# A change to a kernel

A Trainium2 kernel in Tile. Each change is traced through the code before it is run; then its result is given, and at the end why.

## The inputs

From the reference program:

~~~python
D_MODEL = 1024
BATCH = 1
SEQ = 512
DEPTH = 2
CTX_LEN = 256
GRID_W = 64
N_HEADS = 16
N_KV_HEADS = 4
HEAD_DIM = 64
GROUP = N_HEADS // N_KV_HEADS
WINDOW = 128
BLOCK = 128
ROPE_BASE = 10000.0
ROPE_AXIS_DIM = HEAD_DIM // 2
GLA_HEADS = 4
GLA_DK = (D_MODEL // 2) // GLA_HEADS
GLA_DV = D_MODEL // GLA_HEADS
GLA_RANK = 16
GLA_NORMALIZER = 16.0
GLA_CHUNK = 64
D_FF = 4 * D_MODEL
N_MOD = 6
EPS = 1e-6
ATT_Q = N_HEADS * HEAD_DIM
ATT_KV = N_KV_HEADS * HEAD_DIM
GLA_K = GLA_HEADS * GLA_DK
GLA_V = GLA_HEADS * GLA_DV
IN_SIZES = (ATT_Q, ATT_KV, ATT_KV, GLA_K, GLA_K, GLA_V, GLA_V, 2 * GLA_RANK, D_MODEL, D_MODEL)
D_IN = ATT_Q + 2 * ATT_KV + 2 * GLA_K + 2 * GLA_V + 2 * GLA_RANK + 2 * D_MODEL
kernel_name = "hybrid_gqa_gla_prefix_dit"
NEG = -1e30
_drawn_inputs = setup_inputs
def setup_inputs(seed: int = 0) -> dict:
    key = jax.random.key(seed)
    ks = jax.random.split(key, 20)
    nrm = lambda k, shape, s: jax.random.normal(k, shape, dtype=jnp.float32) * s
    D = D_MODEL
    return {
        "x": nrm(ks[0], (BATCH, SEQ, D), 1.0),
        "c": nrm(ks[1], (BATCH, D), 1.0),
        "ctx": nrm(ks[2], (BATCH, CTX_LEN, D), 1.0),
        "c_ctx": nrm(ks[3], (D,), 1.0),
        "w_mod": nrm(ks[4], (DEPTH, D, N_MOD * D), 0.5 * D ** -0.5),
        "b_mod": nrm(ks[5], (DEPTH, N_MOD * D), 0.02),
        "g_norm1": 1.0 + nrm(ks[6], (DEPTH, D), 0.1),
        "w_in": nrm(ks[7], (DEPTH, D, D_IN), D ** -0.5),
        "q_gain": 1.0 + nrm(ks[8], (DEPTH, HEAD_DIM), 0.1),
        "k_gain": 1.0 + nrm(ks[9], (DEPTH, HEAD_DIM), 0.1),
        "sink": nrm(ks[10], (DEPTH, N_HEADS), 0.5),
        "w_decay": nrm(ks[11], (DEPTH, 2, GLA_RANK, GLA_K), GLA_RANK ** -0.5),
        "b_decay": nrm(ks[12], (DEPTH, 2, GLA_K), 0.5),
        "gla_gain": 1.0 + nrm(ks[13], (DEPTH, GLA_DV), 0.1),
        "w_branch_attn": nrm(ks[14], (DEPTH, ATT_Q, D), ATT_Q ** -0.5),
        "w_branch_gla": nrm(ks[15], (DEPTH, GLA_V, D), GLA_V ** -0.5),
        "w_out": nrm(ks[16], (DEPTH, D, D), D ** -0.5),
        "g_norm2": 1.0 + nrm(ks[17], (DEPTH, D), 0.1),
        "w_ff1": nrm(ks[18], (DEPTH, D, D_FF), D ** -0.5),
        "w_ff2": nrm(ks[19], (DEPTH, D_FF, D), D_FF ** -0.5),
    }
def setup_inputs(seed=0):
    import zlib
    import numpy as np
    out = dict(_drawn_inputs(seed))
    spreads = {}
    factors = {'q_gain': 8.0, 'k_gain': 8.0, 'sink': 8.0, 'gla_gain': 3.615}
    for name, (base, spread) in spreads.items():
        noise = np.random.default_rng([zlib.crc32(name.encode()), seed]).standard_normal(out[name].shape)
        drawn = base * np.exp(spread * noise) if base else spread * noise
        out[name] = jnp.asarray(drawn.astype(out[name].dtype))
    for name, factor in factors.items():
        out[name] = (out[name] * factor).astype(out[name].dtype)
    return out
~~~

## The kernel

This version passes the check below. Parts that the changes do not touch are left out, as marked.

~~~python
import math
from contextlib import ExitStack
import numpy as np
import concourse.bass as bass
from concourse import mybir
F32 = mybir.dt.float32
F32R = mybir.dt.float32r
I32 = mybir.dt.int32
U32 = mybir.dt.uint32
ALU = mybir.AluOpType
ACTF = mybir.ActivationFunctionType
AX = mybir.AxisListType.X
PSUM = bass.MemoryType.PSUM
DRAM = bass.MemoryType.DRAM
D = 1024
KD = D // 128
SEQ = 512
CTX = 256
DEPTH = 2
HD = 64
NKV = 4
GH = 4
DV = 256
DFF = 4096
CH = 512
EPS = 1e-6
NEG = -1e30
O_Q, O_K, O_V, O_GQ, O_GK, O_GV, O_GR, O_GA, O_SA, O_SB = np.cumsum(
    [0, 1024, 256, 256, 512, 512, 1024, 1024, 32, 1024]).tolist()
TOK = SEQ + CTX
class Stream:
    def __init__(self, t, off, col):
        self.T, self.off, self.col = t, off, col
        self.tiles = list(range(off // 128, (off + t) // 128))
LAT = Stream(SEQ, 0, 0)
CTXS = Stream(CTX, SEQ, 1)
class Pair:
    def __init__(self, hi, lo):
        self.hi, self.lo = hi, lo
class Net:
    def __init__(self, tc, io, es):
        self.tc, self.nc, self.io = tc, tc.nc, io
        ent = es.enter_context
        self.cp = ent(tc.tile_pool(name="const", bufs=1))
        self.wp = ent(tc.tile_pool(name="w", bufs=3))
        self.tp = ent(tc.tile_pool(name="t2", bufs=6))
        self.yp = ent(tc.tile_pool(name="y", bufs=2))
        self.pp = ent(tc.tile_pool(name="ps", bufs=1, space=PSUM))
        self.dp = ent(tc.tile_pool(name="dr", bufs=1, space=DRAM))
        self.flip = 0
        self.bg = None
        self.beat = 0
    def tick(self, every=2):
        self.beat += 1
        if self.bg is not None and self.beat % every == 0:
            next(self.bg, None)
    def finish_bg(self):
        for _ in self.bg or ():
            pass
        self.bg = None
    def act(self, out, in_, func, **kw):
        return self.nc.scalar.activation(out=out, in_=in_, func=func, **kw)
    def sub(self, out, a, b, eng=None):
        (eng or self.nc.vector).tensor_tensor(out=out, in0=a, in1=b, op=ALU.subtract)
    def mul(self, out, a, b, eng=None):
        (eng or self.nc.vector).tensor_tensor(out=out, in0=a, in1=b, op=ALU.mult)
    def add(self, out, a, b, eng=None):
        (eng or self.nc.vector).tensor_tensor(out=out, in0=a, in1=b, op=ALU.add)
    def copy(self, out, in_, eng):
        if eng is self.nc.scalar:
            self.act(out, in_, ACTF.Copy)
        else:
            eng.tensor_copy(out=out, in_=in_)
    def either(self):
        self.flip ^= 1
        return self.nc.scalar if self.flip else self.nc.vector
    def wide(self, shape, dt, name):
        return self.yp.tile(shape, dt, name=name, tag="wide")
    def t2(self, shape, name, dt=F32):
        return self.tp.tile(shape, dt, name=name, tag="t2")
    def mm(self):
        return self.pp.tile([128, 512], F32, name="mm", tag="mm", bufs=3)
    def pt(self):
        return self.pp.tile([128, 512], F32, name="pt", tag="pt", bufs=3)
    def pair(self, pool, shape, name, bufs=1):
        t = pool.tile([128, 2, *shape], F32R, name=name, tag=name, bufs=bufs)
        return Pair(t[:, 0], t[:, 1])
    def split(self, dst, src, idx, lo_eng=None):
        h, l = dst.hi[idx], dst.lo[idx]
        self.act(h, src, ACTF.Copy)
        self.sub(l, src, h.bitcast(F32), lo_eng)
    def unit(self, loads, shape=(4, 256), lo_eng=None, part=None):
        raw = self.wp.tile([128, *shape], F32, name="raw", tag="raw")
        hi = self.wp.tile([128, *shape], F32R, name="whi", tag="whi")
        lo = self.wp.tile([128, *shape], F32R, name="wlo", tag="wlo")
        loads(raw)
        idx = (slice(None), slice(None), part or slice(None))
        self.act(hi[idx], raw[idx], ACTF.Copy)
        self.sub(lo[idx], raw[idx], hi[idx].bitcast(F32), lo_eng)
        return Pair(hi, lo)
    def panel(self, w, c0, rows=(0, D), lo_eng=None):
        us = []
        for r in range(rows[0], rows[1], 512):
            src = w[r:r + 512, c0:c0 + 256].rearrange("(k p) c -> p k c", p=128)
            us.append(self.unit(lambda t: self.nc.sync.dma_start(out=t, in_=src), lo_eng=lo_eng))
        return us
    def fm(self, ps, us, f, X, n, t0=0):
        nc = self.nc
        ks = [(u, k) for u in us for k in range(u.hi.shape[1])]
        for i, (u, k) in enumerate(ks):
            wh, wl = u.hi[:, k, f * 128:(f + 1) * 128], u.lo[:, k, f * 128:(f + 1) * 128]
            xh, xl = X.hi[:, i, t0:t0 + n], X.lo[:, i, t0:t0 + n]
            nc.tensor.matmul(ps[:, :n], lhsT=wh, rhs=xh, start=(i == 0), stop=False)
            nc.tensor.matmul(ps[:, :n], lhsT=wh, rhs=xl, start=False, stop=False)
            nc.tensor.matmul(ps[:, :n], lhsT=wl, rhs=xh, start=False, stop=(i == len(ks) - 1))
    def tm(self, ps, us, X, t):
        nc = self.nc
        sl = slice(t * 128, (t + 1) * 128)
        total = 4 * len(us)
        for i in range(total):
            u, k = us[i // 4], i % 4
            xh, xl = X.hi[:, i, sl], X.lo[:, i, sl]
            nc.tensor.matmul(ps, lhsT=xh, rhs=u.hi[:, k], start=(i == 0), stop=False)
            nc.tensor.matmul(ps, lhsT=xh, rhs=u.lo[:, k], start=False, stop=False)
            nc.tensor.matmul(ps, lhsT=xl, rhs=u.hi[:, k], start=False, stop=(i == total - 1))
    def setup(self):
        self.nc.scalar.preload_act_table_set("natural_log_exp_and_others")
        nc, cp, io = self.nc, self.cp, self.io
        self.ident = cp.tile([128, 128], F32, name="ident")
        nc.sync.dma_start(out=self.ident, in_=io["cst_ident"])
        self.ones = cp.tile([128, 128], F32, name="ones")
        nc.gpsimd.memset(self.ones, 1.0 / D)
        self.eps = cp.tile([128, 1], F32, name="eps")
        nc.gpsimd.memset(self.eps, EPS)
        self.one_row = cp.tile([1, 128], F32, name="one_row")
        nc.gpsimd.memset(self.one_row, 1.0)
        self.mrows = cp.tile([128, 256], F32, name="mrows")
        nc.gpsimd.memset(self.mrows, 0.0)
        self.xd = self.dp.tile([128, KD, TOK], F32, name="xd")
        rows = cp.tile([16, 128], F32, name="crows")
        nc.sync.dma_start(out=rows[0:8], in_=io["c"].rearrange("o (k p) -> (o k) p", p=128))
        nc.sync.dma_start(out=rows[8:16], in_=io["c_ctx"].rearrange("(k p) -> k p", p=128))
        ps = self.pt()
        nc.tensor.transpose(ps[:, 0:16], rows, self.ident[0:16, 0:16])
        ccol = cp.tile([128, 16], F32, name="ccol")
        self.copy(ccol, ps[:, 0:16], nc.vector)
        e = cp.tile([128, 16], F32, name="cexp")
        self.act(e, ccol, ACTF.Exp, scale=-1.0)
        nc.vector.tensor_scalar_add(e, e, 1.0)
        r = cp.tile([128, 16], F32, name="crec")
        nc.vector.reciprocal(out=r, in_=e)
        self.cs = cp.tile([128, KD, 2], F32, name="cs")
        self.mul(self.cs.rearrange("p k s -> p s k"), ccol.rearrange("p (s k) -> p s k", s=2),
                 r.rearrange("p (s k) -> p s k", s=2))
    def load_x(self, pool, x):
        nc, io = self.nc, self.io
        for st, src in ((CTXS, io["ctx"]), (LAT, io["x"])):
            for i, t in enumerate(st.tiles):
                xin = pool.tile([128, D], F32, name="xin", tag="xin", bufs=3)
                nc.sync.dma_start(out=xin, in_=src[0, i * 128:(i + 1) * 128, :])
                for h in range(2):
                    ps = self.pt()
                    for k in range(4):
                        kk = h * 4 + k
                        nc.tensor.transpose(ps[:, k * 128:(k + 1) * 128], xin[:, kk * 128:(kk + 1) * 128], self.ident)
                    self.copy(x[:, h * 4:h * 4 + 4, t * 128:(t + 1) * 128], ps.rearrange("p (k t) -> p k t", k=4),
                              self.either())
    def layer_small(self, l):
        nc, cp, io = self.nc, self.cp, self.io
        rows = cp.tile([74, 128], F32, name="lrows", tag="lrows")
        at = {}
        n = 0
        for nm, ap in (("b_mod", io["b_mod"][l]), ("g1", io["g_norm1"][l]), ("g2", io["g_norm2"][l]),
                       ("bd0", io["b_decay"][l, 0]), ("bd1", io["b_decay"][l, 1]), ("gg", io["gla_gain"][l])):
            k = ap.shape[0] // 128
            nc.sync.dma_start(out=rows[n:n + k], in_=ap.rearrange("(k p) -> k p", p=128))
            at[nm] = (n, n + k)
            n += k
        ps = self.pt()
        nc.tensor.transpose(ps[:, 0:74], rows, self.ident[0:74, 0:74])
        col = cp.tile([128, 74], F32, name="lcol", tag="lcol", bufs=2)
        self.copy(col, ps[:, 0:74], nc.vector)
        self.col = {nm: col[:, a:b] for nm, (a, b) in at.items()}
        self.mod = cp.tile([128, 6, KD, 2], F32, name="mod", tag="mod", bufs=2)
        self.A = {}
        row = cp.tile([1, 144], F32, name="brow", tag="brow")
        nc.sync.dma_start(out=row[:, 0:64], in_=io["q_gain"][l:l + 1])
        nc.sync.dma_start(out=row[:, 64:128], in_=io["k_gain"][l:l + 1])
        nc.sync.dma_start(out=row[:, 128:144], in_=io["sink"][l:l + 1])
        ps = self.pt()
        nc.tensor.matmul(ps[:, 0:144], lhsT=self.one_row, rhs=row, start=True, stop=True)
        self.gains = cp.tile([128, 2, HD], F32, name="gains", tag="gains", bufs=2)
        self.act(self.gains[:, 0], ps[:, 0:64], ACTF.Copy, scale=HD ** -0.5)
        self.copy(self.gains[:, 1], ps[:, 64:128], nc.vector)
        self.sink = cp.tile([128, 16], F32, name="sink", tag="sink", bufs=2)
        self.copy(self.sink, ps[:, 128:144], nc.vector)
        self.nsink = cp.tile([128, 16], F32, name="nsink", tag="nsink", bufs=2)
        nc.vector.tensor_scalar_mul(self.nsink, self.sink, -1.0)
    def mod_group(self, l, m):
        nc = self.nc
        ps = self.pp.tile([128, 1024], F32, name="S", tag="S")
        for kt in range(KD):
            raw = self.wp.tile([128, D], F32, name="raw", tag="raw")
            nc.sync.dma_start(out=raw, in_=self.io["w_mod"][l, kt * 128:(kt + 1) * 128, m * D:(m + 1) * D])
            for j in range(4):
                nc.tensor.matmul(ps[32 * j:32 * j + 2, 0:256], lhsT=self.cs[:, kt], rhs=raw[:, j * 256:(j + 1) * 256],
                                 start=(kt == 0), stop=(kt == KD - 1))
            if kt < KD - 1:
                yield
        for j in range(4):
            self.copy(self.mrows[32 * j:32 * j + 2], ps[32 * j:32 * j + 2, 0:256], self.either())
        p2 = self.pt()
        for b in range(2):
            nc.tensor.transpose(p2[:, b * 128:(b + 1) * 128], self.mrows[:, b * 128:(b + 1) * 128], self.ident)
        self.add(self.mod[:, m].rearrange("p (j b) s -> p j b s", b=2),
                 p2[:, 0:256].rearrange("p (b j q) -> p j b q", b=2, q=32)[:, :, :, 0:2],
                 self.col["b_mod"][:, m * 8:(m + 1) * 8].rearrange("p (j b o) -> p j b o", b=2, o=1)
                 .to_broadcast([128, 4, 2, 2]))
        if m in (1, 4):
            g = self.col["g1" if m == 1 else "g2"]
            a = self.cp.tile([128, KD, 2], F32, name=f"A{m}", tag=f"A{m}", bufs=2)
            nc.vector.scalar_tensor_tensor(out=a, in0=self.mod[:, m], scalar=1.0,
                                           in1=g.rearrange("p (k o) -> p k o", o=1).to_broadcast([128, KD, 2]),
                                           op0=ALU.add, op1=ALU.mult)
            self.A[1 if m == 1 else 2] = a
        yield
    def norm(self, x, t0, n, which, H):
        nc = self.nc
        tt = slice(t0, t0 + n)
        c = int(t0 >= SEQ)
        A, sh = self.A[which], self.mod[:, 0 if which == 1 else 3]
        acc = self.t2([128, n], "acc")
        for k in range(KD):
            if k == 0:
                self.act(acc, x[:, 0, tt], ACTF.Square)
            else:
                sq = self.t2([128, n], "sq")
                self.act(sq, x[:, k, tt], ACTF.Square)
                self.add(acc, acc, sq)
        ps = self.pt()
        nc.tensor.matmul(ps[:, :n], lhsT=self.ones, rhs=acc, start=True, stop=True)
        rs = self.t2([128, n], "rs")
        self.act(rs, ps[:, :n], ACTF.Ln, bias=self.eps)
        self.act(rs, rs, ACTF.Exp, scale=-0.5)
        for k in range(KD):
            xr = self.t2([128, n], "xr")
            self.mul(xr, x[:, k, tt], rs)
            s, b = A[:, k, c:c + 1], sh[:, k, c:c + 1]
            self.act(H.hi[:, k, tt], xr, ACTF.Identity, scale=s, bias=b)
            nc.vector.tensor_scalar(out=xr, in0=xr, scalar1=s, scalar2=b, op0=ALU.mult, op1=ALU.add)
            self.sub(H.lo[:, k, tt], xr, H.hi[:, k, tt].bitcast(F32), nc.gpsimd if k % 2 else None)
    def attn_consts(self, pool, l):
        nc = self.nc
        self.mask = pool.tile([128, 7, 128], F32, name="mask", bufs=1)
        nc.sync.dma_start(out=self.mask, in_=self.io["cst_mask"])
        rope = self.t2([128, SEQ // 128, 2, HD], "rope")
        nc.sync.dma_start(out=rope, in_=self.io["cst_rope"])
        self.rt = pool.tile([128, 2, SEQ // 128, 2, HD], F32, name="rt", bufs=1)
        for q in range(2):
            g = self.gains[:, q].rearrange("p (o d) -> p o d", o=1).to_broadcast([128, 2 * (SEQ // 128), HD])
            self.mul(self.rt[:, q].rearrange("p t s d -> p (t s) d"), rope.rearrange("p t s d -> p (t s) d"), g, nc.gpsimd)
    def qk_norm(self, pool, ps, q, t):
        nc = self.nc
        p4 = ps[:, 0:256].rearrange("p (h d) -> p h d", d=HD)
        sq = pool.tile([128, 256], F32, name="sq", tag="sq", bufs=1)
        self.act(sq, ps[:, 0:256], ACTF.Square)
        ss = pool.tile([128, 4], F32, name="ss", tag="ss", bufs=2)
# ... lines 268 to 270 left out
        xn = pool.tile([128, 4, HD], F32, name="xn", tag="xn", bufs=2)
        self.mul(xn, p4, ss.rearrange("p (h o) -> p h o", o=1).to_broadcast([128, 4, HD]))
        r = pool.tile([128, 4, HD], F32, name="r", tag="r", bufs=2)
# ... lines 274 to 279 left out
        u = pool.tile([128, 4, HD], F32, name="u", tag="u", bufs=1)
# ... lines 281 to 285 left out
        return r
    def keys(self, pool, H, w, kT, v):
        nc = self.nc
        us = self.panel(w, O_K)
        order = CTXS.tiles + LAT.tiles
        for t in order:
            ps = self.mm()
            self.tm(ps[:, 0:256], us, H, t)
            r = self.qk_norm(pool, ps, 1, t)
            kd = [self.t2([128, NKV, 2, HD], "kd", F32R) for _ in range(2)]
            rb = r.rearrange("p h (o d) -> p h o d", o=1).to_broadcast([128, NKV, 2, HD])
            self.act(kd[0], rb, ACTF.Copy)
            self.sub(kd[1], rb, kd[0].bitcast(F32))
            for s in range(2):
                pt = self.pt()
                for g in range(NKV):
                    nc.tensor.transpose(pt[:, g * 128:(g + 1) * 128],
                                        kd[s][:, g].rearrange("p o d -> p (o d)").bitcast(F32), self.ident)
                self.copy(kT[:, :, s, t * 128:(t + 1) * 128], pt.rearrange("p (g t) -> p g t", g=NKV), self.either())
        us = self.panel(w, O_V)
        for t in order:
            ps = self.mm()
            self.tm(ps[:, 0:256], us, H, t)
            self.copy(v[:, t], ps[:, 0:256], self.either())
    def queries(self, pool, H, us, t):
        nc = self.nc
        ps = self.mm()
        self.tm(ps[:, 0:256], us, H, t)
        r = self.qk_norm(pool, ps, 0, t)
        qh = pool.tile([128, 4, 2, HD], F32R, name="qh", tag="qh", bufs=2)
# ... lines 316 to 321 left out
        qT = pool.tile([128, 4, 128], F32R, name="qT", tag="qT", bufs=2)
        self.copy(qT, pt.rearrange("p (h t) -> p h t", h=4), nc.scalar)
        return qT
    def local(self, t):
        return [b for b in range(t - 1, t + 2) if 0 <= b < SEQ // 128] if t < SEQ // 128 else []
    def scores(self, pool, qT, g, t, kT):
        nc = self.nc
        sm = pool.tile([128, 4], F32, name="rmax", tag="rmax", bufs=2)
        nm = pool.tile([128, 4], F32, name="nm", tag="nm", bufs=2)
        den = pool.tile([128, 4], F32, name="den", tag="den", bufs=2)
        es = pool.tile([128, 4], F32, name="es", tag="es", bufs=2)
        near = self.local(t)
        nl = 128 * len(near)
        nk = CTX + nl
        ps_ = []
        if not near:
            S = self.pp.tile([128, 4, CTX], F32, name="S", tag="S")
            for h in range(4):
                for s in range(2):
                    nc.tensor.matmul(S[:, h], lhsT=qT[:, h], rhs=kT[:, g, s, SEQ:TOK], start=(s == 0), stop=(s == 1))
            nc.vector.tensor_reduce(out=sm, in_=S, axis=AX, op=ALU.max)
        else:
            m0 = 1 if t == 0 else 3 if t == SEQ // 128 - 1 else 0
            mask = self.mask[:, m0:m0 + nk // 128].rearrange("p a b -> p (a b)")
            l0, c0, s0 = (512, 256, 256) if m0 == 3 else (512 - nl, 512, 512 - nl)
        for h in range(4):
            p = pool.tile([128, 640], F32, name="p", tag="p", bufs=7)
            ps_.append(p)
            if near:
                S = self.pp.tile([128, 1024], F32, name="S", tag="S")
                for s in range(2):
                    nc.tensor.matmul(S[:, l0:l0 + nl], lhsT=qT[:, h], rhs=kT[:, g, s, near[0] * 128:near[0] * 128 + nl],
                                     start=(s == 0), stop=(s == 1))
                for s in range(2):
                    nc.tensor.matmul(S[:, c0:c0 + CTX], lhsT=qT[:, h], rhs=kT[:, g, s, SEQ:TOK],
                                     start=(s == 0), stop=(s == 1))
                nc.vector.tensor_tensor_reduce(out=p[:, :nk], in0=S[:, s0:s0 + nk], in1=mask, scale=1.0, scalar=-3e38,
                                               op0=ALU.add, op1=ALU.max, accum_out=sm[:, h:h + 1])
        hs = slice(g * 4, g * 4 + 4)
        nc.vector.scalar_tensor_tensor(out=nm, in0=sm, scalar=-1.0, in1=self.nsink[:, hs], op0=ALU.mult, op1=ALU.min)
        for h in range(4):
            src = ps_[h][:, :nk] if near else S[:, h]
            self.act(ps_[h][:, :nk], src, ACTF.Exp, bias=nm[:, h:h + 1], accum_out=den[:, h:h + 1])
        self.add(es, self.sink[:, hs], nm)
        self.act(es, es, ACTF.Exp)
        self.add(den, den, es)
        nc.vector.reciprocal(out=den, in_=den)
        for h in range(4):
            nc.vector.tensor_scalar_mul(ps_[h][:, :nk], ps_[h][:, :nk], den[:, h:h + 1])
        return ps_
    def values(self, pool, ps_, g, t, v, A):
        nc = self.nc
        ctx = CTXS.tiles
        keys = ctx + self.local(t) if t == SEQ // 128 - 1 else self.local(t) + ctx
        po = self.pt()
        for i, b in enumerate(keys):
            pt = self.pt()
            for h in range(4):
                nc.tensor.transpose(pt[:, h * 128:(h + 1) * 128], ps_[h][:, i * 128:(i + 1) * 128], self.ident)
            pT = self.t2([128, 512], "pT")
            self.copy(pT, pt, self.either())
            for s in range(2):
                nc.tensor.matmul(po[s * 64:(s + 1) * 64, 0:256], lhsT=v[:, b, g * HD:(g + 1) * HD],
                                 rhs=pT[:, s * 256:(s + 1) * 256], start=(i == 0), stop=(i == len(keys) - 1))
        src = po[:, 0:256].rearrange("p (a t) -> p a t", a=2)
        self.split(A, src, (slice(None), slice(None), slice(t * 128, (t + 1) * 128)))
    def attention(self, pool, H, l, kT, v, ya, sts):
        w = self.io["w_in"][l]
        tiles = [t for st in sts for t in st.tiles]
        steps = [(g, t) for g in range(NKV) for t in tiles]
        As, us, qT, ps_ = {}, None, {}, {}
        fills = []
        def start(i):
            nonlocal us
            g, t = steps[i]
            if t == tiles[0]:
                us = self.panel(w, O_Q + g * 256, lo_eng=self.nc.gpsimd)
            qT[i] = self.queries(pool, H, us, t)
        def end(i):
            g, t = steps[i]
            if t == tiles[0]:
                As[g] = self.pair(pool, [2, sts[-1].off + sts[-1].T], "ag", 2)
            self.values(pool, ps_.pop(i), g, t, v, As[g])
            if t == tiles[-1]:
                fills.append(self.branch(self.attn_unit(l, g), As[g], ya, g == 0, sts))
        start(0)
        for i, (g, t) in enumerate(steps):
            if i + 1 < len(steps):
                start(i + 1)
            ps_[i] = self.scores(pool, qT.pop(i), g, t, kT)
            if i:
                end(i - 1)
            for _ in range(2):
                if fills and next(fills[0], self) is self:
                    fills.pop(0)
        end(len(steps) - 1)
        for f in fills:
            for _ in f:
                pass
    def sigmoid(self, out, ps):
        self.act(out, ps, ACTF.Exp, scale=-1.0)
        self.act(out, out, ACTF.Ln, bias=1.0)
        self.act(out, out, ACTF.Exp, scale=-1.0)
    def gate(self, H, l, off, p, sts, use):
        us = self.panel(self.io["w_in"][l], off + p * 256)
        for f in range(2):
            for st in sts:
                ps = self.mm()
                self.fm(ps, us, f, H, st.T, st.off)
                s = self.t2([128, st.T], "sg")
                self.sigmoid(s, ps[:, :st.T])
                use(p * 2 + f, st, s)
            self.tick()
    def attn_unit(self, l, g):
        w = self.io["w_branch_attn"][l, g * 256:(g + 1) * 256].rearrange("(s h d) c -> s d h c", s=2, h=2)
        def make(c):
            def loads(t):
                for s in range(2):
                    self.nc.sync.dma_start(out=t[s * 64:(s + 1) * 64], in_=w[s, :, :, c * 512:(c + 1) * 512])
            return self.unit(loads, shape=(2, 512))
        return make
    def gla_unit(self, l, hd):
        w = self.io["w_branch_gla"][l, hd * 256:(hd + 1) * 256].rearrange("(k p) c -> p k c", p=128)
        def make(c):
            return self.unit(lambda t: self.nc.sync.dma_start(out=t, in_=w[:, :, c * 512:(c + 1) * 512]), shape=(2, 512))
        return make
    def branch(self, make, X, y, first, sts):
        for c in range(2):
            u = make(c)
            for f in range(4):
                j = c * 4 + f
                for st in sts:
                    tt = slice(st.off, st.off + st.T)
                    ps = self.mm()
                    self.fm(ps, [u], f, X, st.T, st.off)
                    if first:
                        self.copy(y[:, j, tt], ps[:, :st.T], self.nc.scalar)
                    else:
                        self.add(y[:, j, tt], ps[:, :st.T], y[:, j, tt])
                self.tick()
                yield
    def project_out(self, Y, l, xn, groups):
        nc = self.nc
        for part in groups:
            for p in range(4):
                us = self.panel(self.io["w_out"][l], p * 256)
                for f in range(2):
                    j = p * 2 + f
                    for t0, n in part:
                        c = int(t0 >= SEQ)
                        xo = self.t2([128, n], "xold")
                        nc.sync.dma_start(out=xo, in_=self.xd[:, j, t0:t0 + n])
                        ps = self.mm()
                        self.fm(ps, us, f, Y, n, t0)
# ... lines 476 to 478 left out
    def gla_consts(self, pool, l):
        nc = self.nc
        self.ml2 = pool.tile([128, 128], F32, name="ml2", bufs=1)
        nc.sync.dma_start(out=self.ml2, in_=self.io["cst_ml2"])
        self.later = pool.tile([128, 128], I32, name="later", bufs=1)
        nc.sync.dma_start(out=self.later, in_=self.io["cst_later"])
        self.reset = pool.tile([128, SEQ], F32, name="reset", bufs=1)
        nc.gpsimd.memset(self.reset, 1.0)
        nc.gpsimd.memset(self.reset.rearrange("p (s t) -> p s t", t=128)[:, :, 0:1], 0.0)
        self.wd = []
        for d in range(2):
            raw = self.t2([128, 512], "wdraw")
            nc.gpsimd.memset(raw, 0.0)
            for b in range(3):
                nc.sync.dma_start(out=raw[32 * b + 16 * d:32 * b + 16 * d + 16], in_=self.io["w_decay"][l, d])
            wd = pool.tile([128, 512], F32R, name=f"wd{d}", bufs=1)
            nc.vector.tensor_copy(out=wd, in_=raw)
            hi = self.t2([128, 512], "wdhi")
            nc.vector.tensor_copy(out=hi[64:96], in_=wd[64:96].bitcast(F32))
            self.sub(wd[64:96], raw[64:96], hi[64:96])
            self.wd.append(wd)
    def gla_low(self, pool, H, l):
        nc = self.nc
        def loads(t):
            src = self.io["w_in"][l][:, O_GA:O_GA + 32].rearrange("(k p) c -> p k c", p=128)
            for r in range(4):
                nc.sync.dma_start(out=t[:, :, r * 32:(r + 1) * 32], in_=src)
        u = self.unit(loads, shape=(8, 128))
        ga = pool.tile([128, TOK], F32R, name="ga", bufs=1)
        for st in (CTXS, LAT):
# ... lines 509 to 516 left out
    def decay(self, st, pool, ga, hd, d):
        nc, T, NT = self.nc, st.T, len(st.tiles)
        ps = self.pt()
        nc.tensor.matmul(ps[:, :T], lhsT=self.wd[d][:, hd * 128:(hd + 1) * 128], rhs=ga[:, st.off:st.off + T],
                         start=True, stop=True)
        b = self.col[f"bd{d}"][:, hd:hd + 1]
        a = self.t2([128, T], "az")
        self.act(a, ps[:, :T], ACTF.Abs, bias=b)
        m = self.t2([128, T], "mz")
        nc.vector.tensor_scalar(out=m, in0=ps[:, :T], scalar1=b, scalar2=0.0, op0=ALU.add, op1=ALU.min)
        self.act(a, a, ACTF.Exp, scale=-1.0)
        self.act(a, a, ACTF.Ln, bias=1.0)
        self.sub(m, m, a)
        pf = self.t2([128, T], "pf")
        src, dst = (m, pf) if d == 0 else (m[:, ::-1], pf[:, ::-1])
        nc.vector.tensor_tensor_scan(out=dst, data0=self.reset[:, :T], data1=src, initial=0.0, op0=ALU.mult, op1=ALU.add)
        p3 = pf.rearrange("p (s t) -> p s t", t=128)
        e1 = pool.tile([128, NT, 1], F32, name="e1", tag=f"e1{d}", bufs=2)
        e2 = pool.tile([128, NT, 1], F32, name="e2", tag=f"e2{d}", bufs=2)
        mid, last = (63, 127) if d == 0 else (64, 0)
        nc.vector.tensor_copy(out=e1, in_=p3[:, :, mid:mid + 1])
        self.sub(p3, p3, e1.to_broadcast([128, NT, 128]))
        self.act(e2, p3[:, :, last:last + 1], ACTF.Exp, scale=1.0 / 16)
        self.act(e1, e1, ACTF.Exp, scale=1.0 / 16)
        ep = self.t2([128, T], "ep")
        en = self.t2([128, T], "en")
        self.act(ep, pf, ACTF.Exp, scale=1.0 / 16)
        self.act(en, pf, ACTF.Exp, scale=-1.0 / 16)
        return ep, en, e1, e2
    def gla_project(self, pool, H, l, hd, sts):
# ... lines 547 to 549 left out
        for u in range(2):
            def loads(t, u=u):
                for j, o in ((0, O_GQ), (1, O_GK)):
                    nc.sync.dma_start(out=t[:, :, j * 128:(j + 1) * 128],
                                      in_=w[u * 512:(u + 1) * 512, o + hd * 128:o + (hd + 1) * 128]
                                      .rearrange("(k p) c -> p k c", p=128))
            us.append(self.unit(loads))
        ks = pool.tile([128, TOK], F32, name="ks", tag="ks", bufs=1)
        qs = pool.tile([128, TOK], F32, name="qs", tag="qs", bufs=1)
        for st in (CTXS, LAT):
            tt = slice(st.off, st.off + st.T)
            ps = self.mm()
            self.fm(ps, us, 1, H, st.T, st.off)
            self.copy(ks[:, tt], ps[:, :st.T], self.either())
            self.tick()
            if st in sts:
                ps = self.mm()
                self.fm(ps, us, 0, H, st.T, st.off)
                self.act(qs[:, tt], ps[:, :st.T], ACTF.Copy, scale=128.0 ** -0.5)
                self.tick()
        us = self.panel(w, O_GV + hd * 256)
        v = pool.tile([128, TOK // 128, DV], F32, name="gv", tag="gv", bufs=1)
        for t in CTXS.tiles + LAT.tiles:
            ps = self.mm()
            self.tm(ps[:, 0:256], us, H, t)
            self.copy(v[:, t], ps[:, 0:256], self.either())
            self.tick()
        return qs, ks, v
    def gla_scan(self, st, pool, ga, hd, qs, ks, v, sfin, full):
        nc, T = self.nc, st.T
        first = st is CTXS
        tt = slice(st.off, st.off + T)
        nm = "c" if first else "l"
        qd, kd, S = [], [], []
        for d in range(2):
            ep, en, e1, e2 = self.decay(st, pool, ga, hd, d)
            if full:
                q = pool.tile([128, T], F32, name="qd", tag=f"qd{nm}{d}", bufs=1)
                self.mul(q, qs[:, tt], ep, nc.gpsimd)
                qd.append(q)
            k = pool.tile([128, T], F32, name="kd", tag=f"kd{nm}{d}", bufs=1)
            self.mul(k, ks[:, tt], en)
            kd.append(k)
            order = list(range(len(st.tiles)))[::1 if d == 0 else -1]
            states = {}
            prev = None
            for i, s in enumerate(order):
                cur = None
                if i or not first:
                    cur = pool.tile([128, DV], F32, name="st", tag=f"st{d}", bufs=4)
                    if i:
                        nc.vector.tensor_scalar(out=cur, in0=prev, scalar1=e2[:, order[i - 1]], scalar2=e1[:, s],
                                                op0=ALU.mult, op1=ALU.mult)
                    else:
                        nc.vector.tensor_scalar_mul(cur, sfin[:, d], e1[:, s])
                states[s] = cur
                if i == len(order) - 1 and not first:
                    break
                pt = self.pt()
                nc.tensor.transpose(pt[:, 0:128], k[:, s * 128:(s + 1) * 128], self.ident)
                kt = pool.tile([128, 128], F32, name="kt", tag="kt", bufs=2)
                self.copy(kt, pt[:, 0:128], self.either())
                pu = self.pt()
                nc.tensor.matmul(pu[:, 0:256], lhsT=kt, rhs=v[:, st.tiles[s]], start=True, stop=True)
                prev = pool.tile([128, DV], F32, name="upd", tag="upd", bufs=2)
                if cur is None:
                    self.copy(prev, pu[:, 0:256], nc.vector)
                else:
                    self.add(prev, pu[:, 0:256], cur)
                if i == len(order) - 1:
                    nc.vector.tensor_scalar_mul(sfin[:, d], prev, e2[:, s])
            S.append(states)
        return qd, kd, S
    def gla_read(self, st, pool, qd, kd, S, v, sg, G):
        nc = self.nc
        n = len(st.tiles)
        on = pool.tile([128, n, DV], F32, name="on", tag="on", bufs=1)
        for s in range(n):
            sl = slice(s * 128, (s + 1) * 128)
            pa = self.pt()
            for d in range(2):
                nc.tensor.matmul(pa[:, d * 128:(d + 1) * 128], lhsT=kd[d][:, sl], rhs=qd[d][:, sl], start=True, stop=True)
            a = pool.tile([128, 128], F32, name="a", tag="a", bufs=2)
            self.mul(a, pa[:, 0:128], self.ml2)
            nc.vector.copy_predicated(a, self.later.bitcast(U32), pa[:, 128:256])
            po = self.pt()
            mms = [(a, v[:, st.tiles[s]])] + [(qd[d][:, sl], S[d][s]) for d in range(2) if S[d][s] is not None]
            for i, (x, y) in enumerate(mms):
                nc.tensor.matmul(po[:, 0:256], lhsT=x, rhs=y, start=(i == 0), stop=(i == len(mms) - 1))
            ss = pool.tile([128, 1], F32, name="gss", tag="gss", bufs=2)
            self.act(on[:, s], po[:, 0:256], ACTF.Square, accum_out=ss)
            self.act(ss, ss, ACTF.Ln, scale=1.0 / DV, bias=self.eps)
            self.act(ss, ss, ACTF.Exp, scale=-0.5)
            nc.vector.tensor_scalar_mul(on[:, s], po[:, 0:256], ss)
        for f in range(2):
            pt = self.pt()
            for s in range(n):
                nc.tensor.transpose(pt[:, s * 128:(s + 1) * 128], on[:, s, f * 128:(f + 1) * 128], self.ident)
            o = self.t2([128, st.T], "glo")
            self.mul(o, pt[:, :st.T], sg[f])
            self.split(G, o, (slice(None), f, slice(st.off, st.off + st.T)))
    def gla(self, pool, H, l, ya, yb, sts):
        nc = self.nc
        w = self.io["w_in"][l]
        ga = self.gla_low(pool, H, l)
        fill = iter(())
        def use(j, st, s):
            tt = slice(st.off, st.off + st.T)
            self.mul(ya[:, j, tt], ya[:, j, tt], s, nc.gpsimd)
        for hd in range(GH):
            qs, ks, v = self.gla_project(pool, H, l, hd, sts)
            sfin = pool.tile([128, 2, DV], F32, name="sfin", tag="sfin", bufs=1)
            scans = {}
            for st in (CTXS, LAT):
                scans[st] = self.gla_scan(st, pool, ga, hd, qs, ks, v, sfin, st in sts)
            for _ in fill:
                pass
            us = self.panel(w, O_GR + hd * 256)
            sg = {}
            for st in sts:
                for f in range(2):
                    ps = self.mm()
                    self.fm(ps, us, f, H, st.T, st.off)
                    s = pool.tile([128, st.T], F32, name="sgr", tag=f"sgr{st.col}{f}", bufs=1)
                    self.sigmoid(s, ps[:, :st.T])
                    nc.vector.scalar_tensor_tensor(out=s, in0=ps[:, :st.T], scalar=self.col["gg"][:, f:f + 1], in1=s,
                                                   op0=ALU.mult, op1=ALU.mult)
                    sg[st, f] = s
                    self.tick()
            G = self.pair(pool, [2, sts[-1].off + sts[-1].T], "G")
            for st in sts:
                self.gla_read(st, pool, *scans[st], v, [sg[st, f] for f in range(2)], G)
            self.gate(H, l, O_SA, hd, sts, use)
            fill = self.branch(self.gla_unit(l, hd), G, yb, hd == 0, sts)
        return fill
    def mix(self, l, x, H, sts, groups):
        tc, io = self.tc, self.io
        for t0, n in [(SEQ, CTX), (0, 256), (256, 256)]:
            self.norm(x, t0, n, 1, H)
        if l == 0:
            self.nc.sync.dma_start(out=self.xd, in_=x)
        with tc.tile_pool(name="at", bufs=1, reuse_waits="tile") as pool:
            self.attn_consts(pool, l)
            kT = self.wide([128, NKV, 2, TOK], F32R, "kT")
            v = pool.tile([128, TOK // 128, 256], F32, name="v", bufs=1)
            self.keys(pool, H, io["w_in"][l], kT, v)
            ya = self.wide([128, KD, TOK], F32, "ya")
            self.attention(pool, H, l, kT, v, ya, sts)
        with tc.tile_pool(name="gl", bufs=1, reuse_waits="tile") as pool:
            self.gla_consts(pool, l)
            if l == 0:
                self.bg = self.mods(0, (2, 3, 4, 5))
            yb = self.wide([128, KD, TOK], F32, "yb")
            fill = self.gla(pool, H, l, ya, yb, sts)
            for _ in fill:
                pass
        return ya, yb
    def merge(self, l, H, ya, yb, Y, sts):
        def use(j, st, s):
            tt = slice(st.off, st.off + st.T)
            y = yb[:, j, tt]
            self.mul(y, y, s)
            self.add(y, y, ya[:, j, tt], self.nc.gpsimd)
            self.split(Y, y, (slice(None), j, tt))
        for p in range(4):
            self.gate(H, l, O_SB, p, sts, use)
    def relu2(self, ps, n, hid, f, t0):
        tt = slice(t0, t0 + n)
        r = self.t2([128, n], "r")
        self.act(r, ps[:, :n], ACTF.Relu)
        self.act(hid.hi[:, f, tt], r, ACTF.Square)
        self.mul(r, r, r)
        self.sub(hid.lo[:, f, tt], r, hid.hi[:, f, tt].bitcast(F32))
    def mlp(self, l, x, H, groups, done):
        nc, io, tc = self.nc, self.io, self.tc
        width = max(t0 + n for part in groups for t0, n in part)
        whole = [(0, SEQ)] + ([(SEQ, CTX)] if width > SEQ else [])
        halves = [g for part in groups for g in part]
        nch = DFF // CH
        with tc.tile_pool(name="ml", bufs=1, reuse_waits="tile") as pool:
            for ch in range(nch):
                hid = self.pair(pool, [4, width], "hid", 2)
                for p in range(2):
                    us = self.panel(io["w_ff1"][l], ch * CH + p * 256)
                    for f in range(2):
                        for t0, n in (halves if ch == 0 else whole):
                            ps = self.mm()
                            self.fm(ps, us, f, H, n, t0)
                            self.relu2(ps, n, hid, p * 2 + f, t0)
                        self.tick()
                for part in (groups if ch == nch - 1 else [whole]):
                    for p in range(4):
                        us = self.panel(io["w_ff2"][l], p * 256, rows=(ch * CH, (ch + 1) * CH), lo_eng=nc.gpsimd)
                        for f in range(2):
                            j = p * 2 + f
# ... lines 745 to 754 left out
    def output(self, pool, x, t0, n):
        nc = self.nc
        for t in range(t0 // 128, (t0 + n) // 128):
            o = pool.tile([128, D], F32, name="o", tag="o", bufs=2)
            for h in range(2):
                ps = self.pt()
                for k in range(4):
                    nc.tensor.transpose(ps[:, k * 128:(k + 1) * 128], x[:, h * 4 + k, t * 128:(t + 1) * 128], self.ident)
                self.copy(o[:, h * 512:(h + 1) * 512], ps, self.either())
            nc.sync.dma_start(out=self.io["out"][0, t * 128:(t + 1) * 128, :], in_=o)
    def mods(self, l, ms):
        for m in ms:
            yield from self.mod_group(l, m)
    def mods_next(self, l):
        self.layer_small(l)
        yield
        yield from self.mods(l, range(6))
    def run(self):
# ... lines 773 to 776 left out
        with tc.tile_pool(name="in", bufs=2, reuse_waits="tile") as pool:
# ... lines 778 to 780 left out
        for l in range(DEPTH):
# ... lines 782 to 784 left out
            with tc.tile_pool(name="h", bufs=1, side="right", reuse_waits="tile") as hp:
                H = self.pair(hp, [KD, TOK], "H")
                ya, yb = self.mix(l, x, H, sts, groups)
                width = SEQ if last else TOK
                ypool = tc.tile_pool(name="yp", bufs=1, reuse_waits="tile")
                yp = ypool.__enter__()
                Y = self.pair(yp, [KD, width], "Y")
                self.merge(l, H, ya, yb, Y, sts)
                self.finish_bg()
            with tc.tile_pool(name="h2", bufs=1, side="right", reuse_waits="tile") as hp:
# ... lines 795 to 804 left out
                def done(part):
                    for t0, n in part:
                        if not last:
                            nc.sync.dma_start(out=self.xd[:, :, t0:t0 + n], in_=x[:, :, t0:t0 + n])
                        else:
                            self.output(op, x, t0, n)
                with tc.tile_pool(name="ou", bufs=2) as op:
                    self.mlp(l, x, h2, groups, done)
                self.finish_bg()
def hybrid_kernel(tc, io):
    with ExitStack() as es:
        Net(tc, io, es).run()
# ... lines 817 to 834 left out
_INS = ["x", "c", "ctx", "c_ctx", "w_mod", "b_mod", "g_norm1", "w_in", "q_gain", "k_gain", "sink", "w_decay", "b_decay",
        "gla_gain", "w_branch_attn", "w_branch_gla", "w_out", "g_norm2", "w_ff1", "w_ff2"]
def kernel(**inputs):
# ... lines 838 to 843 left out
    for name, a in given.items():
        arrays[f"in_{name}"] = a
        io[name] = nc.dram_tensor(f"in_{name}", a.shape, mybir.dt.from_np(a.dtype), kind="ExternalInput").ap()
    io["out"] = nc.dram_tensor("out_0", (1, SEQ, D), F32, kind="ExternalOutput").ap()
# ... lines 848 to 852 left out
~~~

## The check

Each version is built for the chip and then run in the instruction-level simulator with its race detector on. The run must end, and the outputs must be finite and agree with the reference within bounds. A version can fail by a data race, a semaphore race, a deadlock, NaN or inf, wrong values, a read of memory that it has not written, or a refusal by the build. The simulator fills memory that was never written with NaN and refuses most reads of bytes that still belong to an earlier tile. Tile gives a tile its slot at its first write; tiles of one tag take their slots in the order in which the code first writes them, while other ready work may be reordered; a deadlock over slots is found when the kernel is built. The race detector takes semaphore waits and drains, with what follows from them, as order. Queue order serves between TensorE's matmuls and transposes, except in the row-tile case below; on another engine it does not order a compute instruction's write after an earlier compute instruction's read, whatever the distance. It also counts as data races, when nothing orders them, two engines on one PSUM bank and 32-partition quadrant, reads included; two matmuls from different row tiles of one tiling mode into one bank and quadrant; and two Pool instructions in which different Q7 cores both read or both write the same 16 partitions, the cores being counted from each operand's start partition. A wait on an engine's compute instruction covers its earlier compute instructions. Most reads of SBUF or PSUM bytes last written under another tensor's name are refused, padding included.

## Change 1, to the kernel above

~~~diff
--- before.py
+++ after.py
@@ -42,7 +42,7 @@
         self.tc, self.nc, self.io = tc, tc.nc, io
         ent = es.enter_context
         self.cp = ent(tc.tile_pool(name="const", bufs=1))
-        self.wp = ent(tc.tile_pool(name="w", bufs=3))
+        self.wp = ent(tc.tile_pool(name="w", bufs=4))
         self.tp = ent(tc.tile_pool(name="t2", bufs=6))
         self.yp = ent(tc.tile_pool(name="y", bufs=2))
         self.pp = ent(tc.tile_pool(name="ps", bufs=1, space=PSUM))
@@ -90,7 +90,7 @@
         self.act(h, src, ACTF.Copy)
         self.sub(l, src, h.bitcast(F32), lo_eng)
     def unit(self, loads, shape=(4, 256), lo_eng=None, part=None):
-        raw = self.wp.tile([128, *shape], F32, name="raw", tag="raw")
+        raw = self.wp.tile([128, *shape], F32, name="raw", tag="raw", bufs=3)
         hi = self.wp.tile([128, *shape], F32R, name="whi", tag="whi")
         lo = self.wp.tile([128, *shape], F32R, name="wlo", tag="wlo")
         loads(raw)
@@ -134,10 +134,9 @@
         nc.gpsimd.memset(self.eps, EPS)
         self.one_row = cp.tile([1, 128], F32, name="one_row")
         nc.gpsimd.memset(self.one_row, 1.0)
-        self.mrows = cp.tile([128, 256], F32, name="mrows")
-        nc.gpsimd.memset(self.mrows, 0.0)
+        self.gd = self.dp.tile([128, 6, TOK], F32, name="gd")
         self.xd = self.dp.tile([128, KD, TOK], F32, name="xd")
-        rows = cp.tile([16, 128], F32, name="crows")
+        rows = self.t2([16, 128], "crows")
         nc.sync.dma_start(out=rows[0:8], in_=io["c"].rearrange("o (k p) -> (o k) p", p=128))
         nc.sync.dma_start(out=rows[8:16], in_=io["c_ctx"].rearrange("(k p) -> k p", p=128))
         ps = self.pt()
@@ -167,7 +166,7 @@
                               self.either())
     def layer_small(self, l):
         nc, cp, io = self.nc, self.cp, self.io
-        rows = cp.tile([74, 128], F32, name="lrows", tag="lrows")
+        rows = self.t2([74, 128], "lrows")
         at = {}
         n = 0
         for nm, ap in (("b_mod", io["b_mod"][l]), ("g1", io["g_norm1"][l]), ("g2", io["g_norm2"][l]),
@@ -183,7 +182,7 @@
         self.col = {nm: col[:, a:b] for nm, (a, b) in at.items()}
         self.mod = cp.tile([128, 6, KD, 2], F32, name="mod", tag="mod", bufs=2)
         self.A = {}
-        row = cp.tile([1, 144], F32, name="brow", tag="brow")
+        row = self.t2([1, 144], "brow")
         nc.sync.dma_start(out=row[:, 0:64], in_=io["q_gain"][l:l + 1])
         nc.sync.dma_start(out=row[:, 64:128], in_=io["k_gain"][l:l + 1])
         nc.sync.dma_start(out=row[:, 128:144], in_=io["sink"][l:l + 1])
@@ -200,18 +199,20 @@
         nc = self.nc
         ps = self.pp.tile([128, 1024], F32, name="S", tag="S")
         for kt in range(KD):
-            raw = self.wp.tile([128, D], F32, name="raw", tag="raw")
+            raw = self.wp.tile([128, D], F32, name="raw", tag="raw", bufs=3)
             nc.sync.dma_start(out=raw, in_=self.io["w_mod"][l, kt * 128:(kt + 1) * 128, m * D:(m + 1) * D])
             for j in range(4):
                 nc.tensor.matmul(ps[32 * j:32 * j + 2, 0:256], lhsT=self.cs[:, kt], rhs=raw[:, j * 256:(j + 1) * 256],
                                  start=(kt == 0), stop=(kt == KD - 1))
             if kt < KD - 1:
                 yield
+        rows = self.t2([128, 256], "mrows")
+        nc.gpsimd.memset(rows, 0.0)
         for j in range(4):
-            self.copy(self.mrows[32 * j:32 * j + 2], ps[32 * j:32 * j + 2, 0:256], self.either())
+            self.copy(rows[32 * j:32 * j + 2], ps[32 * j:32 * j + 2, 0:256], self.either())
         p2 = self.pt()
         for b in range(2):
-            nc.tensor.transpose(p2[:, b * 128:(b + 1) * 128], self.mrows[:, b * 128:(b + 1) * 128], self.ident)
+            nc.tensor.transpose(p2[:, b * 128:(b + 1) * 128], rows[:, b * 128:(b + 1) * 128], self.ident)
         self.add(self.mod[:, m].rearrange("p (j b) s -> p j b s", b=2),
                  p2[:, 0:256].rearrange("p (b j q) -> p j b q", b=2, q=32)[:, :, :, 0:2],
                  self.col["b_mod"][:, m * 8:(m + 1) * 8].rearrange("p (j b o) -> p j b o", b=2, o=1)
@@ -385,7 +386,7 @@
                                  rhs=pT[:, s * 256:(s + 1) * 256], start=(i == 0), stop=(i == len(keys) - 1))
         src = po[:, 0:256].rearrange("p (a t) -> p a t", a=2)
         self.split(A, src, (slice(None), slice(None), slice(t * 128, (t + 1) * 128)))
-    def attention(self, pool, H, l, kT, v, ya, sts):
+    def attention(self, pool, H, l, kT, v, ya, sts, gates):
         w = self.io["w_in"][l]
         tiles = [t for st in sts for t in st.tiles]
         steps = [(g, t) for g in range(NKV) for t in tiles]
@@ -400,7 +401,10 @@
         def end(i):
             g, t = steps[i]
             if t == tiles[0]:
-                As[g] = self.pair(pool, [2, sts[-1].off + sts[-1].T], "ag", 2)
+                while fills:
+                    for _ in fills.pop(0):
+                        pass
+                As[g] = self.pair(pool, [2, sts[-1].off + sts[-1].T], "ag", 1)
             self.values(pool, ps_.pop(i), g, t, v, As[g])
             if t == tiles[-1]:
                 fills.append(self.branch(self.attn_unit(l, g), As[g], ya, g == 0, sts))
@@ -411,11 +415,13 @@
             ps_[i] = self.scores(pool, qT.pop(i), g, t, kT)
             if i:
                 end(i - 1)
-            for _ in range(2):
+            for _ in range(3):
                 if fills and next(fills[0], self) is self:
                     fills.pop(0)
+            if i % (len(steps) // 6) == 1:
+                next(gates, None)
         end(len(steps) - 1)
-        for f in fills:
+        for f in [*fills, gates]:
             for _ in f:
                 pass
     def sigmoid(self, out, ps):
@@ -432,6 +438,7 @@
                 self.sigmoid(s, ps[:, :st.T])
                 use(p * 2 + f, st, s)
             self.tick()
+            yield
     def attn_unit(self, l, g):
         w = self.io["w_branch_attn"][l, g * 256:(g + 1) * 256].rearrange("(s h d) c -> s d h c", s=2, h=2)
         def make(c):
@@ -584,10 +591,10 @@
         for d in range(2):
             ep, en, e1, e2 = self.decay(st, pool, ga, hd, d)
             if full:
-                q = pool.tile([128, T], F32, name="qd", tag=f"qd{nm}{d}", bufs=1)
+                q = qs[:, tt] if d else pool.tile([128, T], F32, name="qd", tag=f"qd{nm}", bufs=1)
                 self.mul(q, qs[:, tt], ep, nc.gpsimd)
                 qd.append(q)
-            k = pool.tile([128, T], F32, name="kd", tag=f"kd{nm}{d}", bufs=1)
+            k = ks[:, tt] if d else pool.tile([128, T], F32, name="kd", tag=f"kd{nm}", bufs=1)
             self.mul(k, ks[:, tt], en)
             kd.append(k)
             order = list(range(len(st.tiles)))[::1 if d == 0 else -1]
@@ -679,7 +686,8 @@
             G = self.pair(pool, [2, sts[-1].off + sts[-1].T], "G")
             for st in sts:
                 self.gla_read(st, pool, *scans[st], v, [sg[st, f] for f in range(2)], G)
-            self.gate(H, l, O_SA, hd, sts, use)
+            for _ in self.gate(H, l, O_SA, hd, sts, use):
+                pass
             fill = self.branch(self.gla_unit(l, hd), G, yb, hd == 0, sts)
         return fill
     def mix(self, l, x, H, sts, groups):
@@ -694,7 +702,7 @@
             v = pool.tile([128, TOK // 128, 256], F32, name="v", bufs=1)
             self.keys(pool, H, io["w_in"][l], kT, v)
             ya = self.wide([128, KD, TOK], F32, "ya")
-            self.attention(pool, H, l, kT, v, ya, sts)
+            self.attention(pool, H, l, kT, v, ya, sts, self.gates_early(H, l, sts))
         with tc.tile_pool(name="gl", bufs=1, reuse_waits="tile") as pool:
             self.gla_consts(pool, l)
             if l == 0:
@@ -711,8 +719,18 @@
             self.mul(y, y, s)
             self.add(y, y, ya[:, j, tt], self.nc.gpsimd)
             self.split(Y, y, (slice(None), j, tt))
-        for p in range(4):
-            self.gate(H, l, O_SB, p, sts, use)
+        for j in range(6):
+            for st in sts:
+                s = self.t2([128, st.T], "sg")
+                self.nc.sync.dma_start(out=s, in_=self.gd[:, j, st.off:st.off + st.T])
+                use(j, st, s)
+        for _ in self.gate(H, l, O_SB, 3, sts, use):
+            pass
+    def gates_early(self, H, l, sts):
+        def keep(j, st, s):
+            self.nc.sync.dma_start(out=self.gd[:, j, st.off:st.off + st.T], in_=s)
+        for p in range(3):
+            yield from self.gate(H, l, O_SB, p, sts, keep)
     def relu2(self, ps, n, hid, f, t0):
         tt = slice(t0, t0 + n)
         r = self.t2([128, n], "r")
~~~

### Trace

1. The diff, hunk by hunk.
 - `__init__`: pool `w` goes from 3 to 4 slots, so tags `whi` and `wlo` have 4.
 - `unit` and `mod_group`: `raw` is pinned at 3 slots.
 - `setup`: `mrows` leaves the const pool, DRAM tile `gd` [128, 6, 768] appears, and `crows` becomes a `t2` tile.
 - `layer_small`: `lrows` and `brow` become `t2` tiles.
 - `mod_group`: a `t2` tile `mrows` is zeroed and filled for each group.
 - `attention`: it takes a generator `gates`. Fills are drained before a new `ag`, and `ag` has 1 slot. There are three fill steps per trip, and one gate step every `len(steps) // 6` trips.
 - `gate`: it becomes a generator that yields after each `f`.
 - `gla_scan`: direction 1 works in place in `qs` and `ks`; the tags `qd`/`kd` lose their direction suffix.
 - `gla`, `mix`, `merge`, `gates_early`: the gate generator is drained or passed on; six of the eight SB gate panels' halves are stored in `gd` and reloaded.

2. Space. `whi` and `wlo` are [128, 4, 256] fp32, 4 KiB a partition each, so the pool grows by 8 KiB. The const pool loses `mrows` 1 KiB, `crows` and `lrows` 0.5 KiB each, and `brow` 576 bytes. The attention pool loses one `ag` of 2·2·768·4 = 12 KiB. The GLA pool loses 3 KiB of `qd` and 3 KiB of `kd`. In layer 0 both phases end no larger than before. In the MLP the growth is about 5.4 KiB over roughly w 36, t2 12, y 48, H 48, hid 48 and a few KiB of constants, near 198 KiB; against the roughly 208 KiB usable that the Trainium skill gives for SBUF this leaves room. Parts of `run` and `mlp` are not printed, so the sum is approximate.

3. `mrows` as a `t2` tile: is every byte written before the transposes? `nc.gpsimd.memset(rows, 0.0)` covers all 128 × 256 elements, and the four copies replace partitions 32j and 32j+1. The tile is in SBUF, so Pool may write it. The transposes read the full tile afterwards. `lrows` has 48+8+8+4+4+2 = 74 rows, all loaded; `brow` loads columns 0:64, 64:128 and 128:144. Nothing is read unwritten.

4. In-place `qs` and `ks`: does anything need the old values? For d=0, `q` and `k` are separate tiles computed from `qs[:, tt]` and `ks[:, tt]`. For d=1 the product goes over its own input, element for element, in the same access pattern. The context columns 512:768 and latent columns 0:512 are disjoint, and the next head takes a new `ks` from `gla_project`. No later line wants the unscaled data.

5. `gd`: written at indices j = 0..5 by `keep` (p = 0, 1, 2 with f = 0, 1), read in `merge` for the same j and the same columns, under the same tile. `merge` computes p = 3, j = 6, 7, itself. The generator is exhausted by `for f in [*fills, gates]`, so all six are stored. Both sides run over the same `sts`.

6. `ag` with one slot: `end` at `t == tiles[0]` drains the pending branch before `self.pair(... "ag", 1)`, so the old tile's last read precedes the new tile's first write in code. That closes.

7. Slots of `whi`: how many are live when the generators interleave? Three holders exist. The query panel `us` holds 2 units from `start` of a group's first tile to `start` of its last. A gate panel, `us = self.panel(...)`, now holds 2 units across `yield`, since `f` = 1 reads both. A branch holds 1 unit across four yields. Together that could be 5 against 4 slots. The order must be run by hand.

8. Layer 1 (latent tiles only): 16 steps, `16 // 6` = 2, gate steps at i = 1, 3, 5, and so on.
 - Gate panel p0 lives from i=1 to 3, p1 from 5 to 7, p2 from 9 to 11.
 - Query panels start at i = 3, 7, 11, beside a gate panel: 2 + 2 = 4.
 - Branches begin at i = 4, 8, 12 and are drained by `end` at i = 5, 9, 13, before that trip's gate step: 2 + 1 = 3.
 
 Four slots suffice here.

9. Layer 0. The line setting `sts` is in the unprinted part of `run`, but `width = SEQ if last else TOK` and the context needed by layer 1 require both streams there, so 6 tiles and 24 steps. `24 // 6` = 4, so `if i % (len(steps) // 6) == 1` fires at i = 1, 5, 9, 13, 17, 21.
 - i=1: gate p0, f=0. Live: query g0 2 + gate 2 = 4.
 - i=5: `start(6)` takes panel g1. Panel g0 was last read by `start(5)` at i=4; p0 is still held, so 4. Then gate p0, f=1 runs, its last read.
 - i=6: `end(5)` appends branch g0, and its first `next` takes a unit: 2 + 1 = 3. At i=7, `end(6)` drains it.
 - i=9: the generator leaves p0, takes panel p1 and does f=0: 2 + 2 = 4. Its f=1 will come at i=13.
 - i=11: `start(12)` takes panel g2; g1 ended with `start(11)` at i=10. Live: 2 + 2 = 4.
 - i=12: `end(11)` finishes t = tiles[-1] of g1 and appends its branch. `for _ in range(3)` calls `next`, and `make(0)` calls `unit`, the fifth `whi`. Panel g2 has reads to come in `start(14)` to `start(17)`. Panel p1 has its f=1 reads to come at i=13. All four slots are held.

10. Could later work be moved ahead to free a slot? The gate's f=1 needs `ps = self.mm()`, and the branch's `ps = self.mm()` at i=12 stands before it in code. Tiles of one tag are first written in code order, so the gate's `mm` cannot be first written until the branch's `mm` has been. The branch's `mm` is first written by a matmul whose `lhsT` is the fifth unit. Releasing panel g2 instead needs `queries` for steps 14 to 17, each of which takes an `mm` later than the branch's. So: the fifth `whi` waits for p1 or g2; both wait for a later `mm`; that `mm` waits for the branch's; the branch's waits for the fifth `whi`. The cycle is closed on every schedule, and the same holds for `wlo`.

11. Remaining: `raw` with 3 slots is read only by the split or the `w_mod` matmuls, so no generator holds one across a yield. `t2` tiles `sg` are stored or used before the yield, so they add no standing holder.

12. Weighing: data flow, `gd`, in-place GLA and space show no fault in the printed lines. The slot cycle at layer 0, i=12, is certain once both streams are processed, and it is found when the kernel is built, before any simulated instruction. The forecast is a deadlock over the `whi`/`wlo` slots.

Verdict before the run: it deadlocks (chance of passing: 4 in 100).

### Result

The version deadlocked.

~~~text
DeadlockException: Deadlock detected!
Tile whi_3057 (needed by I-3061, InstActivation from kernel.py::62) is waiting for a slot of tag 'whi' (without tag= or offset=, a tile's tag is its name) of pool 'w' (bufs=4); all of that tag's slots are held by whi_2644, whi_2650, whi_2831, whi_2837.
Tile raw_3791 (needed by I-3794, InstDMACopy from kernel.py::105) is waiting for a slot of tag 'raw' (without tag= or offset=, a tile's tag is its name) of pool 'w' (bufs=3); all of that tag's slots are held by raw_3056, raw_3220, raw_3785.
Tile p_3184 (needed by I-3190, InstCustomDveAnt from kernel.py::359) is waiting for a slot of tag 'p' (without tag= or offset=, a tile's tag is its name) of pool 'at' (bufs=7); all of that tag's slots are held by p_2994, p_3001, p_3008, p_3015, p_3163, p_3170, p_3177.
If the tiles on a line above must be live at the same time, raise bufs= for their tag or give some of them another tag.
  line 866, in kernel: with _tile.TileContext(nc) as tc:
~~~

## Trying a fix

Steps 9 and 10 found it: whi_2644 and whi_2650 are gate panel p1, whi_2831 and whi_2837 query panel g2, whi_3057 the branch's unit; the waits for raw_3791 and p_3184 follow. The `yield` between the panel's halves must go, so that no gate panel outlives its trip.

~~~diff
--- before.py
+++ after.py
@@ -419,5 +419,5 @@
                 if fills and next(fills[0], self) is self:
                     fills.pop(0)
-            if i % (len(steps) // 6) == 1:
+            if i % (len(steps) // 3) == 1:
                 next(gates, None)
         end(len(steps) - 1)
@@ -439,5 +439,5 @@
                 use(p * 2 + f, st, s)
             self.tick()
-            yield
+        yield
     def attn_unit(self, l, g):
         w = self.io["w_branch_attn"][l, g * 256:(g + 1) * 256].rearrange("(s h d) c -> s d h c", s=2, h=2)
~~~

Gate panels now run whole, at i = 1, 9, 17 of 24 steps and i = 1, 6, 11 of 16. Branches start at i = 6, 12, 18 and i = 4, 8, 12 and drain one trip later, so none is open beside a gate: at most 2 + 2 slots, or 2 + 1. No space is added. What remains is a fault that the build's deadlock hid, in the `gd` reload, the in-place scan or the `t2` rows; the printed lines show none. Chance of passing: 86 in 100.

The patched version passed the check.

The run confirms that the slot cycle is gone and that no second fault showed; the patched version was not run on a chip. The patch cures the fault, by the order of the work. It gives up the spacing of a panel's two halves over separate trips. By the counts, moving `yield` alone would suffice; neither hunk was tested alone. The 24 and the 16 steps rest on the unprinted `sts` line.

## Why change 1 failed

The rule is that tiles of one tag are first written in code order, so a holder that needs a later `mm` cannot release its slots to work whose `mm` comes first. It comes from the check's description; the message confirms the full slots. Before the change, gates ran to completion outside `attention`, and a query panel plus a branch need 3 of 3 slots.

On a chip. The build stops while the instructions are being ordered, so no program exists and nothing reaches a chip.

The trace in hindsight. The forecast was right. Steps 9 and 10 decided it: the count 2 + 2 + 1 against 4 slots at layer 0, i=12, and the `mm` order that closes the cycle. The message's four holders and one waiter of tag `whi` fit them.

Step 7 counts one yield too many for a branch: the unit's last read, at `f` = 3, stands before the fourth `yield`, so the unit is held across three. The slot counts are unchanged. Steps 8 and 9 rested on the unprinted `sts` line, taking 16 steps in layer 1 and 24 in layer 0. The message states neither count. Step 2's total rested on unprinted parts of `run` and `mlp`, and 198 KiB is low if it is read as the sum after the growth: the buffers named and the 5.4 KiB make 197.4 KiB before any constant. The patched version keeps those buffers and builds, so the layout fits. No second fault was named, and none showed.

To carry over. When a helper that holds pool slots becomes a generator interleaved with others, count the slots each holder keeps across every yield, trip by trip, and check whether the work that frees them must first write a tag later than the blocked work.
